# A change to a kernel

A Trainium2 kernel in raw Bass. Each change is traced through the code before it is run; then its result is given, and at the end why.

## The inputs

From the reference program:

~~~python
D_MODEL = 1024
BATCH = 1
SEQ = 512
DEPTH = 1
DA_HEADS = 8
DA_HEAD_DIM = 64
DA_V_DIM = 2 * DA_HEAD_DIM
DA_QK_WIDTH = DA_HEADS * 2 * DA_HEAD_DIM
DA_V_WIDTH = DA_HEADS * DA_V_DIM
DA_Q_BLOCK = 128
SSD_D_INNER = 2 * D_MODEL
SSD_HEAD_DIM = 64
SSD_HEADS = SSD_D_INNER // SSD_HEAD_DIM
SSD_GROUPS = 4
SSD_HEADS_PER_GROUP = SSD_HEADS // SSD_GROUPS
SSD_D_STATE = 128
SSD_BC_WIDTH = SSD_GROUPS * SSD_D_STATE
SSD_XBC_WIDTH = SSD_D_INNER + 2 * SSD_BC_WIDTH
SSD_CONV = 4
SSD_CHUNK = 256
DT_MIN = 0.001
DT_MAX = 0.1
N_BRANCHES = 2
IN_SPLITS = (DA_QK_WIDTH, DA_QK_WIDTH, DA_V_WIDTH, SSD_D_INNER, SSD_XBC_WIDTH, SSD_HEADS, N_BRANCHES * D_MODEL)
IN_WIDTH = sum(IN_SPLITS)
PEER_N_KEYS = 128
PEER_N_EXPERTS = PEER_N_KEYS * PEER_N_KEYS
PEER_HEADS = 8
PEER_TOPK = 16
PEER_QUERY_DIM = 256
PEER_HALF_DIM = PEER_QUERY_DIM // 2
PEER_TOKEN_BLOCK = 512
ALPHA = (2 * DEPTH) ** 0.25
BETA = (8 * DEPTH) ** -0.25
EPS = 1e-5
DEPTH_2 = 2
CHUNK = 64
N_MIXERS = 2
NEG = -1e30
def setup_inputs(seed=0):
    out = dict(first_inputs(seed))
    for name, value in second_inputs(seed + 1).items():
        if name != "x":
            out[name + "_2"] = value
    return out
def setup_inputs(seed=0):
    import zlib
    import numpy as np
    out = dict(_drawn_inputs(seed))
    spreads = {}
    factors = {'b_ada': 5.397,
     'conv_b': 8.0,
     'd_skip': 8.0,
     'ssd_norm_w': 6.539,
     'lambda_q1': 5.484,
     'lambda_k1': 8.0,
     'lambda_q2': 8.0,
     'lambda_k2': 8.0,
     'da_subln_w': 7.525,
     'rw_w2_2': 8.0,
     'rw_a0_2': 8.0,
     'rw_k_k_2': 8.0,
     'rw_k_a_2': 8.0,
     'rw_gn_w_2': 8.0,
     'rw_gn_b_2': 23.952,
     'ml_conv_b_2': 8.0,
     'ml_b_i_2': 64.0,
     'ml_hn_w_2': 8.0}
    for name, (base, spread) in spreads.items():
        noise = np.random.default_rng([zlib.crc32(name.encode()), seed]).standard_normal(out[name].shape)
        drawn = base * np.exp(spread * noise) if base else spread * noise
        out[name] = jnp.asarray(drawn.astype(out[name].dtype))
    for name, factor in factors.items():
        out[name] = (out[name] * factor).astype(out[name].dtype)
    return out
~~~

## The kernel

This version passes the check below. Parts that the changes do not touch are left out, as marked.

~~~python
from contextlib import ExitStack
import numpy as np
import concourse.bass as bass
from concourse import mybir
ALU = mybir.AluOpType
ACT = mybir.ActivationFunctionType
AX_X = mybir.AxisListType.X
F32 = mybir.dt.float32
F32R = mybir.dt.float32r
I32 = mybir.dt.int32
U32 = mybir.dt.uint32
P = 128
S = 512
D = 1024
KT = D // P
TB = S // P
# ... lines 17 to 24 left out
SSD_HEADS = 32
# ... lines 26 to 39 left out
def ds(start, n):
    return bass.ds(start, n)
class Chain:
    def __init__(self, eng, sem):
        self.eng, self.sem, self.n = eng, sem, 0
    def restart(self):
        self.eng.sem_clear(self.sem)
        self.n = 0
    def __call__(self, ins):
        ins.then_inc(self.sem, 1)
        self.n += 1
        self.eng.wait_ge(self.sem, self.n)
class Phase:
# ... lines 53 to 57 left out
    def sb(self, name, shape, dt=F32):
        return self.ctx.enter_context(self.nc.sbuf_tensor(f"{self.name}_{name}", shape, dt))
    def ps(self, name, shape, dt=F32):
        return self.ctx.enter_context(self.nc.psum_tensor(f"{self.name}_{name}", shape, dt))
    def sem(self, name):
        s = self.ctx.enter_context(self.nc.semaphore(f"{self.name}_{name}"))
        self.sems.append(s)
        return s
    def block(self):
        return self.nc.Block()
# ... lines 68 to 74 left out
        last = nc.tensor.matmul(out, w[:, k], x[:, k], start=(k == 0), stop=(k == n - 1))
# ... lines 76 to 80 left out
        last = nc.tensor.matmul(out, w[1][:, k], x[0][:, k], start=False, stop=(k == n - 1))
    return last
def w_tile(dram, t, n=1):
    return dram[ds(t, n)].rearrange("a p k n -> (a p) k n")
def tile_at(buf, t):
    return buf[:, ds(t, 1)].rearrange("p a n -> p (a n)")
def setup_phase(nc, io, C):
    with Phase(nc, "setup") as ph:
        loaded, made, chain_s, v_s = ph.sem("loaded"), ph.sem("made"), ph.sem("chain"), ph.sem("vchain")
# ... lines 90 to 98 left out
        ps = ph.ps("ps", [P, 2])
        lsum = ph.sem("lsum")
        with ph.block() as block:
            @block.sync
            def _(sp):
                sp.dma_start(C.X[:], io["x"]).then_inc(loaded, 16)
                sp.dma_start(C.vec[:], io["vec"]).then_inc(loaded, 16)
            @block.gpsimd
            def _(pool):
# ... lines 108 to 116 left out
                for h in range(2):
                    r = slice(64 * h, 64 * h + 64)
                    link(nc.gpsimd.affine_select(out=C.keep64[r], in_=C.ones[r, 0:64], compare_op=ALU.is_ge, fill=0.0,
# ... lines 120 to 132 left out
            def _(dve):
                link = Chain(dve, v_s)
# ... lines 135 to 146 left out
                dve.wait_ge(loaded, 32)
# ... lines 148 to 155 left out
            def _(pe):
                pe.wait_ge(made, 1)
                pe.wait_ge(lsum, 1)
                nc.tensor.matmul(ps[:], C.ones[:], lamp[:], start=True, stop=True).then_inc(lsum, 1)
            @block.scalar
            def _(act):
                act.wait_ge(lsum, 2)
# ... lines 163 to 234 stand in the diff
            @block.vector
            def _(dve):
                for k in range(KT):
                    nc.vector.tensor_scalar(C.H[:, k], C.X[:, k], C.m(layer, part + 1, k), C.m(layer, part, k),
                                            ALU.mult, ALU.add)
def norm_phase(nc, C, name, src, dst, groups, size, count, eps, weight=None, bias=None, center=False, mod=None,
               times=None):
    with Phase(nc, name) as ph:
        squared, summed, sqrt_in, rooted = (ph.sem(n) for n in ("squared", "summed", "sqrt_in", "rooted"))
        centered, averaged, chain_s = ph.sem("centered"), ph.sem("averaged"), ph.sem("chain")
        RING = 4
        sq = ph.sb("sq", [P, RING, S])
# ... lines 247 to 249 left out
        acc = ph.ps("acc", [P, 2, S])
        avg = ph.ps("avg", [P, S])
        tiles = groups * size
        with ph.block() as block:
            @block.tensor
            def _(pe):
                if center:
                    for t in range(tiles):
                        last = nc.tensor.matmul(avg[:], C.ones[:], src[:, t], start=(t == 0), stop=(t == tiles - 1))
                    last.then_inc(averaged, 1)
                for t in range(tiles):
                    g = t // size
                    pe.wait_ge(squared, t + 1)
                    if g >= 2:
                        pe.wait_ge(sqrt_in, g - 1)
                    nc.tensor.matmul(acc[:, g % 2], C.ones[:], sq[:, t % RING], start=(t % size == 0),
                                     stop=(t % size == size - 1)).then_inc(summed, 1)
            @block.scalar
            def _(act):
# ... lines 269 to 271 left out
                for t in range(tiles):
                    if center:
                        act.wait_ge(centered, t + 1)
                    if t >= RING:
                        act.wait_ge(summed, t - RING + 1)
                    nc.scalar.activation(sq[:, t % RING], src[:, t], ACT.Square).then_inc(squared, 1)
# ... lines 278 to 281 left out
            def _(dve):
# ... lines 283 to 289 left out
                def spread(g):
                    dve.wait_ge(rooted, g + 1)
                    link(nc.vector.reciprocal(inv[:, g % 2], var[:, g % 2]))
                    for t in range(g * size, g * size + size):
                        if weight is None:
                            ins = nc.vector.tensor_tensor(dst[:, t], src[:, t], inv[:, g % 2], ALU.mult)
                        else:
                            ins = nc.vector.scalar_tensor_tensor(out=dst[:, t], in0=src[:, t], scalar=weight(t),
# ... lines 298 to 303 left out
                        if mod is not None:
                            layer, part = mod
# ... lines 306 to 314 left out
def attention_phase(nc, io, C, out):
    with Phase(nc, "attn") as ph:
# ... lines 317 to 321 left out
        chain_s = ph.sem("chain")
# ... lines 323 to 328 left out
        at = ph.sb("at", [P, TB, S])
# ... lines 330 to 336 left out
            def _(sp):
                with sp.Fori(0, HEADS_DA) as i:
                    for n, t in enumerate((T_Q, T_K, T_V)):
                        sp.wait_ge(projected, 3 * i + 1)
                        sp.dma_start(w[:, n], w_tile(io["w_in"], i + t)).then_inc(w_loaded[n], 16)
# ... lines 342 to 474 left out
        loaded = [ph.sem(f"loaded{r}") for r in range(ring)]
        projected, kept, epi = ph.sem("projected"), ph.sem("kept"), ph.sem("epilogue")
        w = ph.sb("w", [P, ring, kt, P])
        extra = [ph.sb(n, shape) for n, shape in spaces]
        acc = ph.ps("acc", [P, ring, S])
        with ph.block() as block:
            @block.sync
            def _(sp):
                with sp.Fori(0, count // ring) as i:
                    for r in range(ring):
                        sp.wait_ge(projected, ring * i + r + 1)
                        sp.dma_start(w[:, r], w_tile(weights, i * ring + (first + r))).then_inc(loaded[r], 16)
            @block.tensor
            def _(pe):
                pe.sem_inc(projected, ring)
                with pe.Fori(0, count // ring) as i:
                    for r in range(ring):
                        pe.wait_ge(loaded[r], 16 * (i + 1))
                        pe.wait_ge(kept, ring * i + r + 1)
                        product(nc, acc[:, r], w[:, r], src, kt).then_inc(projected, 1)
# ... lines 495 to 503 left out
                def _(act):
                    keep(act, Chain(act, epi))
            else:
                @block.vector
                def _(dve):
                    keep(dve, Chain(dve, epi))
def conv_silu_front(nc, dve, link, u, x, taps, bias, col):
    link(nc.vector.tensor_scalar(x, u[:, 0:S], taps(0, col), bias(col), ALU.mult, ALU.add))
    for n in range(1, 4):
        ins = nc.vector.scalar_tensor_tensor(out=x, in0=u[:, n:n + S], scalar=taps(n, col), in1=x,
# ... lines 514 to 517 left out
CB_AT = [0, 512, 896, 1152]
# ... lines 519 to 521 left out
def ssd_setup_phase(nc, io, C, cb, cumc, dtc):
    with Phase(nc, "ssdset") as ph:
# ... lines 524 to 527 left out
        chain_s, chain2_s, zero_s = ph.sem("chain"), ph.sem("chain2"), ph.sem("zeroed")
# ... lines 529 to 533 left out
        t0, t1, dt, cum, one = (ph.sb(n, [32, S]) for n in ("t0", "t1", "dt", "cum", "one"))
# ... lines 535 to 540 left out
        with ph.block() as block:
            @block.sync
            def _(sp):
                sp.dma_start(wdt[:], io["w_dt"]).then_inc(dt_loaded, 16)
                with sp.Fori(0, TILES) as i:
                    sp.wait_ge(projected, i + 1)
                    sp.dma_start(w[:], w_tile(io["w_in"], i + T_B)).then_inc(w_loaded, 16)
                sp.wait_ge(cum_ready, 2)
                sp.dma_start(io["cum"], cum[:]).then_inc(stored, 16)
                sp.wait_ge(stored, 16)
# ... lines 551 to 592 left out
            def _(dve):
# ... lines 594 to 616 left out
                for n in range(SSD_GROUPS * TB):
                    g, sb = n // TB, n % TB
                    dve.wait_ge(cb_ready, n + 1)
                    at = CB_AT[sb]
# ... lines 621 to 627 left out
    for sb in range(TB):
        last = nc.vector.tensor_scalar(e[:, cb_slice(sb)], rows[:, sb * P:S], col(sb), 0.0, ALU.subtract, ALU.min)
    return last
def ssd_phase(nc, io, C, out, cb, cumc, dtc):
    with Phase(nc, "ssd") as ph:
# ... lines 633 to 637 left out
        chain_s = ph.sem("chain")
# ... lines 639 to 650 left out
        with ph.block() as block:
            @block.sync
            def _(sp):
                with sp.Fori(0, SSD_TILES) as i:
                    sp.wait_ge(projected, 2 * i + 1)
                    sp.dma_start(wx[:], w_tile(io["w_in"], i + T_XS)).then_inc(wx_loaded, 16)
                    sp.dma_start(wz[:], w_tile(io["w_in"], i + T_Z)).then_inc(wz_loaded, 16)
                    sp.wait_ge(shifted, 2 * i + 1)
                    for h in range(2):
                        sp.dma_start(rows[:, h], io["cum"][ds(2 * i + h, 1)].broadcast_to([P, S])
                                     ).then_inc(rows_loaded, 16)
# ... lines 662 to 691 left out
            def _(act):
# ... lines 693 to 695 left out
                with act.Fori(0, SSD_TILES) as i:
                    act.wait_ge(conv_done, i + 1)
                    act.wait_ge(projected, 2 * i + 2)
                    nc.scalar.activation(u[:, 3:], proj[:, 0], ACT.Copy).then_inc(kept, 1)
# ... lines 700 to 708 left out
                    nc.scalar.activation(xt[:], tp[:], ACT.Copy).then_inc(turn_kept, 1)
            @block.vector
            def _(dve):
# ... lines 712 to 714 left out
                link = Chain(dve, chain_s)
                with dve.Fori(0, SSD_GROUPS) as g:
                    with dve.Fori(0, 4) as j:
                        i = dve.snap(g * 4 + j)
                        link.restart()
# ... lines 720 to 724 left out
                        for h in range(2):
                            decay_weights(nc, dve, e[:, h], rows[:, h],
                                          lambda sb: cumc[:, sb, ds(2 * i + h, 1)]).then_inc(shifted, 1)
                        for h in range(2):
                            dve.wait_ge(exp_done, 2 * i + h + 1)
                            for sb in range(TB):
                                last = nc.vector.scalar_tensor_tensor(
                                    out=wt[:, h, cb_slice(sb)], in0=e[:, h, cb_slice(sb)],
                                    scalar=dtc[:, sb, ds(2 * i + h, 1)],
                                    in1=cb[:, ds(g, 1), cb_slice(sb)].rearrange("p a n -> p (a n)"),
                                    op0=ALU.mult, op1=ALU.mult)
                            last.then_inc(weighted, 1)
                        dve.wait_ge(y_ready, i + 1)
                        dve.wait_ge(x_ready, i + 2)
                        link(nc.vector.scalar_tensor_tensor(out=y[:], in0=x[:], scalar=C.v("d_skip", i), in1=yp[:],
                                                            op0=ALU.mult, op1=ALU.add))
                        dve.wait_ge(kept, 2 * i + 3)
                        link(nc.vector.tensor_tensor(tile_at(out, i), y[:], z[:], ALU.mult))
# ... lines 743 to 793 stand in the diff
        loaded = [ph.sem(f"loaded{r}") for r in range(SLOTS)]
        x_high, x_low, w_high, w_low, projected, kept, chain_s = (ph.sem(n) for n in (
            "x_high", "x_low", "w_high", "w_low", "projected", "kept", "chain"))
        if halves is None:
            xh, xl = ph.sb("xh", [P, kt, S], F32R), ph.sb("xl", [P, kt, S], F32R)
        else:
# ... lines 800 to 803 left out
        acc = ph.ps("acc", [P, SLOTS, S])
        COL = 48 * layer + 8 * part
        with ph.block() as block:
            @block.sync
            def _(sp):
                with sp.Fori(0, KT // SLOTS) as i:
                    for r in range(SLOTS):
                        sp.wait_ge(w_low, SLOTS * i + r + 1)
                        sp.dma_start(wf[:, r], w_tile(weights, SLOTS * i + r)).then_inc(loaded[r], 16)
            @block.gpsimd
            def _(pool):
                pool.sem_inc(w_low, SLOTS)
                with pool.Fori(0, KT // SLOTS) as i:
                    for r in range(SLOTS):
                        pool.wait_ge(w_high, SLOTS * i + r + 1)
                        nc.gpsimd.tensor_tensor(wl[:, r], wf[:, r], wh[:, r], ALU.subtract).then_inc(w_low, 1)
            @block.scalar
            def _(act):
                def w_highs(i, r):
                    act.wait_ge(loaded[r], 16 * (i + 1))
                    act.wait_ge(projected, SLOTS * i + r + 1)
                    nc.scalar.activation(wh[:, r], wf[:, r], ACT.Copy).then_inc(w_high, 1)
                for r in range(SLOTS):
                    w_highs(0, r)
                    if src is not None:
                        for k in range(r * kt // SLOTS, (r + 1) * kt // SLOTS):
                            nc.scalar.activation(xh[:, k], src[:, k], ACT.Copy).then_inc(x_high, 1)
# ... lines 831 to 864 left out
def first_block(nc, io, C):
# ... lines 866 to 868 left out
    with ExitStack() as ctx:
        def sb(name, shape):
            return ctx.enter_context(nc.sbuf_tensor(name, shape, F32))
# ... lines 872 to 880 left out
        mixed = sb("mixed", [P, KT, S])
# ... lines 882 to 886 left out
HEADS_PEER, TOPK = 8, 16
# ... lines 888 to 893 left out
def peer_select_phase(nc, io, C, sel):
    with Phase(nc, "select") as ph:
        w_loaded, keys_loaded = [ph.sem(f"w_loaded{n}") for n in range(2)], ph.sem("keys_loaded")
        names = ("projected", "q_kept", "scored", "score_kept", "selected", "turned", "turn_kept", "exp_in", "exp_out")
        (projected, q_kept, scored, score_kept, selected, turned, turn_kept, exp_in, exp_out) = (
            ph.sem(n) for n in names)
        chain_s = ph.sem("chain")
# ... lines 901 to 920 left out
        with ph.block() as block:
            @block.sync
            def _(sp):
                sp.dma_start(keys[:], io["keys"]).then_inc(keys_loaded, 16)
                with sp.Fori(0, HEADS_PEER) as i:
                    for j in range(2):
                        sp.wait_ge(projected, 2 * i + j + 1)
                        sp.dma_start(w[:, j], w_tile(io["w_query"], 2 * i + j)).then_inc(w_loaded[j], 16)
# ... lines 929 to 975 left out
            def _(dve):
# ... lines 977 to 979 left out
                with dve.Fori(0, HEADS_PEER) as i:
# ... lines 981 to 996 left out
                    at = ds(i * TOPK, TOPK)
# ... lines 998 to 1015 left out
            def _(act):
                for k in range(kt):
                    nc.scalar.activation(hi[:, k], src[:, k], ACT.Copy).then_inc(rounded, 1)
            @block.vector
            def _(dve):
                for k in range(kt):
                    dve.wait_ge(rounded, k + 1)
                    nc.vector.tensor_tensor(lo[:, k], src[:, k], hi[:, k], ALU.subtract)
def gates_phase(nc, io, C, sel):
    GROUP = 4
    SLOTS = 2
    with Phase(nc, "gates") as ph:
        names = ("rows_ready", "crossed", "gates_kept", "stored")
        rows_ready, crossed, gates_kept, stored = (ph.sem(n) for n in names)
        gates = ph.sb("gates", [P, 2, P, P])
# ... lines 1031 to 1049 left out
            def _(pe):
                with pe.Fori(0, TB * PASSES) as i:
                    for b in range(SLOTS):
                        pe.wait_ge(rows_ready, SLOTS * i + b + 1)
                        pe.wait_ge(gates_kept, SLOTS * i + b + 1)
                        for r in range(GROUP):
                            n = b * GROUP + r
                            last = nc.tensor.matmul(cross[:, b, r], second[:, n], first[:, n],
                                                    start=True, stop=True)
                        last.then_inc(crossed, 1)
# ... lines 1060 to 1072 left out
            def _(sp):
                for tb in range(TB):
                    sp.wait_ge(gates_kept, (tb + 1) * SLOTS * PASSES + SLOTS)
                    if tb:
                        sp.wait_ge(stored, 16 * tb)
                    sp.dma_start(io["gates"][:, :, tb * P:(tb + 1) * P].rearrange("i j t -> j i t"),
                                 gates[:, tb % 2]).then_inc(stored, 16)
                sp.wait_ge(stored, 16 * TB)
def experts_phase(nc, io, C):
    G = 2
    STEPS = P // G
    Y_BANKS = 4
    with ExitStack() as ctx:
# ... lines 1086 to 1088 left out
        ph = ctx.enter_context(Phase(nc, "experts"))
# ... lines 1090 to 1092 left out
        (u_high, u_low, v_high, v_low, u_used, gelu_done, weighted, w_high, w_low, summed, added) = (
            ph.sem(n) for n in names)
        chain_s = ph.sem("chain")
        u, uh, ul = ph.sb("u", [P, G, KT, P]), ph.sb("uh", [P, G, KT, P], F32R), ph.sb("ul", [P, G, KT, P], F32R)
        v, vh, vl = ph.sb("v", [P, G, D]), ph.sb("vh", [P, G, D], F32R), ph.sb("vl", [P, G, D], F32R)
        gates, act_sb, wts = ph.sb("gates", [P, G, S]), ph.sb("act", [P, G, S]), ph.sb("wts", [P, G, S])
# ... lines 1099 to 1102 left out
        with ph.block() as block:
# ... lines 1104 to 1167 left out
            def _(pe):
# ... lines 1169 to 1173 left out
                def add_values(i, slot):
                    pe.wait_ge(v_low, G * i + 2 * G)
                    pe.wait_ge(w_low, G * i + 2 * G)
                    for k in range(KT):
                        pe.wait_ge(added, KT * i + k + 1)
                        cols = slice(k * P, (k + 1) * P)
                        product3(nc, y[:, k % Y_BANKS], (vh[:, :, cols], vl[:, :, cols]),
                                 (wh[:, slot], wl[:, slot]), G).then_inc(summed, 1)
                pe.sem_inc(u_used, G)
                pe.sem_inc(summed, KT)
# ... lines 1184 to 1190 left out
                add_values(STEPS - 1, 1)
            @block.vector
            def _(dve):
                link = Chain(dve, chain_s)
                link(nc.vector.memset(total[:], 0.0))
                dve.sem_inc(weighted, G)
                dve.sem_inc(w_low, G)
                dve.sem_inc(added, Y_BANKS)
                def weights(i, slot):
                    for r in range(G):
# ... lines 1201 to 1203 left out
                        nc.vector.tensor_tensor(wts[:, r], act_sb[:, r], gates[:, r], ALU.mult).then_inc(weighted, 1)
# ... lines 1205 to 1208 left out
                def add(i):
                    for k in range(KT):
                        dve.wait_ge(summed, KT * i + k + 1 + KT)
                        nc.vector.tensor_tensor(total[:, k], total[:, k], y[:, k % Y_BANKS], ALU.add).then_inc(added, 1)
                weights(0, 0)
                with dve.Fori(0, STEPS // 2 - 1) as i:
# ... lines 1215 to 1217 left out
                weights(STEPS - 1, 1)
                add(STEPS - 2)
                add(STEPS - 1)
                dve.wait_ge(added, KT * STEPS + Y_BANKS)
# ... lines 1222 to 1226 left out
               bias=lambda t: C.v("ln2_b", t), center=True)
def peer_block(nc, io, C):
    with nc.sbuf_tensor("sel", [P, 3, S], F32) as sel:
        peer_select_phase(nc, io, C, sel)
        gates_phase(nc, io, C, sel)
    experts_phase(nc, io, C)
FF_TILES = 22
# ... lines 1234 to 1240 stand in the diff
        hid_l = ctx.enter_context(nc.sbuf_tensor(f"hid_l{layer}", [P, FF_TILES, S], F32R))
        with Phase(nc, f"up{layer}") as ph:
            BANKS, SLOTS = 4, 2
            loaded = [ph.sem(f"loaded{r}") for r in range(SLOTS)]
            (x_high, x_low, w_high, w_low, projected, silu_done, made, kept, hid_high) = (ph.sem(n) for n in (
                "x_high", "x_low", "w_high", "w_low", "projected", "silu_done", "made", "kept", "hid_high"))
            xh, xl = ph.sb("xh", [P, KT, S], F32R), ph.sb("xl", [P, KT, S], F32R)
# ... lines 1248 to 1250 left out
            acc = ph.ps("acc", [P, BANKS, S])
            ROUNDS = FF_TILES // 2
            with ph.block() as block:
                @block.sync
                def _(sp):
                    with sp.Fori(0, ROUNDS) as i:
                        for b in range(BANKS):
                            sp.wait_ge(w_low, BANKS * i + b + 1)
                            sp.dma_start(wf[:, b % SLOTS], w_tile(io["w_gu"], i * BANKS + (2 * FF_TILES * layer + b))
                                         ).then_inc(loaded[b % SLOTS], 16)
                @block.gpsimd
                def _(pool):
                    pool.sem_inc(w_low, SLOTS)
                    with pool.Fori(0, ROUNDS) as i:
                        for b in range(BANKS):
                            pool.wait_ge(w_high, BANKS * i + b + 1)
                            nc.gpsimd.tensor_tensor(wl[:, b % SLOTS], wf[:, b % SLOTS], wh[:, b % SLOTS], ALU.subtract
                                                    ).then_inc(w_low, 1)
                @block.tensor
                def _(pe):
                    pe.sem_inc(projected, SLOTS)
                    with pe.Fori(0, ROUNDS) as i:
                        for b in range(BANKS):
# ... lines 1274 to 1276 left out
                            for k in range(KT):
                                if b == 0:
                                    pe.wait_ge(x_low, k + 1)
                                nc.tensor.matmul(acc[:, b], wh[:, s, k], xh[:, k], start=(k == 0), stop=False)
                                nc.tensor.matmul(acc[:, b], wh[:, s, k], xl[:, k], start=False, stop=False)
                                last = nc.tensor.matmul(acc[:, b], wl[:, s, k], xh[:, k], start=False,
# ... lines 1283 to 1285 left out
                def _(act):
                    act.sem_inc(silu_done, 2)
                    def w_highs(i, b):
                        s = b % SLOTS
                        act.wait_ge(loaded[s], 32 * i + 16 * (b // SLOTS + 1))
                        act.wait_ge(projected, BANKS * i + b + 1)
                        nc.scalar.activation(wh[:, s], wf[:, s], ACT.Copy).then_inc(w_high, 1)
                    def silu(i, n):
                        act.wait_ge(projected, BANKS * i + 2 * n + 1 + SLOTS)
                        act.wait_ge(made, 2 * i + n + 1)
                        nc.scalar.activation(act_sb[:, n], acc[:, 2 * n], ACT.Silu).then_inc(silu_done, 1)
# ... lines 1297 to 1336 left out
def rwkv_project_phase(nc, io, C, rkv, wl, al, gl, gl2):
    with Phase(nc, "rwproj") as ph:
        loaded = [ph.sem(f"loaded{r}") for r in range(2)]
        small_loaded, mixed, projected, kept, small_done, part_done, diff_s = (ph.sem(n) for n in (
# ... lines 1341 to 1345 left out
        acc = ph.ps("acc", [P, 2, S])
# ... lines 1347 to 1350 left out
            def _(sp):
                sp.dma_start(ws[:], io["w_rw_small"]).then_inc(small_loaded, 16)
                with sp.Fori(0, 12) as i:
                    for r in range(2):
                        sp.wait_ge(projected, 2 * i + r + 1)
                        sp.dma_start(w[:, r], w_tile(io["w_rw"], 2 * i + r)).then_inc(loaded[r], 16)
# ... lines 1357 to 1416 left out
def rwkv_order():
    steps = [("at", "v"), ("akt", "v"), ("atm", "s"), ("bhm", "s"), ("khm", "s"), ("vtm", "s"), ("x0", "s")]
# ... lines 1419 to 1430 left out
def rwkv_heads_phase(nc, io, C, rkv, wl, al, gl, gl2):
    R = Rounds(rwkv_order())
    NR, NS, NV = len(R.order), R.counts["s"], R.counts["v"]
    BANKS = 5
    with Phase(nc, "rw") as ph:
# ... lines 1436 to 1439 left out
        chain_s, chain_p = ph.sem("chain"), ph.sem("pchain")
        w2, a2 = ph.sb("w2", [64, P]), ph.sb("a2", [64, P])
        g2, g2b = ph.sb("g2", [P, P]), ph.sb("g2b", [32, P])
        T = {n: ph.sb(n, [P, S]) for n in ("sgw", "a", "g", "kk0", "sq", "cum", "ce", "dc", "kk", "k2", "ka", "rt",
                                           "bon", "inv")}
        wc = ph.sb("wc", [P, CHUNKS])
        bd = {n: ph.sb(n, [P, CHUNKS, P]) for n in ("at", "bt", "kt", "bh", "kh")}
        vb = ph.sb("vb", [P, CHUNKS, P])
        M = {n: ph.sb("m_" + n, [P, CHUNKS, P]) for n in ("AT", "akt", "lev", "x", "y", "q")}
# ... lines 1449 to 1453 left out
        bank = ph.ps("bank", [P, BANKS, 4, P])
        side = ph.ps("side", [P, 3, S])
        def half(buf, q):
# ... lines 1457 to 1464 left out
            def _(sp):
                with sp.Fori(0, KT) as i:
                    sp.wait_ge(lora_done, 3 * i + 1)
                    for dst, src in ((w2, io["w2"][ds(i, 1)]), (a2, io["a2"][ds(i, 1)]),
                                     (g2, io["g2"][ds(i, 1), 0:P]), (g2b, io["g2"][ds(i, 1), P:160])):
                        sp.dma_start(dst[:], src.rearrange("a p n -> (a p) n")).then_inc(lora_loaded, 16)
# ... lines 1471 to 1559 left out
                    nc.tensor.matmul(side[:, 0], C.ones_bd[:], T["cum"][:], start=True, stop=True).then_inc(sums, 1)
# ... lines 1561 to 1612 left out
            def _(pool):
                for n, buf in enumerate([*bd.values(), vb]):
                    nc.gpsimd.memset(buf[:].rearrange("p a n -> p (a n)"), 0.0).then_inc(front_p, 1)
# ... lines 1616 to 1627 left out
                    link(nc.vector.tensor_tensor_scan(T["cum"][:], C.carry[:], T["sgw"][:], 0.0, ALU.mult, ALU.add))
# ... lines 1629 to 1704 left out
                    nc.vector.tensor_copy(T["cum"][:], side[:, 2]).then_inc(back_v, 1)
                    dve.wait_ge(back_v, 3 * i + 1)
                    dve.wait_ge(sums, 4 * i + 3)
                    nc.vector.scalar_tensor_tensor(out=T["cum"][:], in0=side[:, 0], scalar=-1.0 / CHUNK, in1=T["cum"][:],
                                                   op0=ALU.mult, op1=ALU.add).then_inc(back_v, 1)
# ... lines 1710 to 1715 left out
                    link(nc.vector.scalar_tensor_tensor(out=T["cum"][:], in0=T["cum"][:], scalar=C.v("gn_w", i),
                                                        in1=T["inv"][:], op0=ALU.mult, op1=ALU.mult))
                    link(nc.vector.scalar_tensor_tensor(out=T["cum"][:], in0=T["cum"][:], scalar=C.v("gn_b", i),
                                                        in1=T["bon"][:], op0=ALU.add, op1=ALU.add))
# ... lines 1720 to 1724 left out
        loaded, projected, bias_ready, capped, front, logged, rows_ready, em_s, turned, stored = (
            ph.sem(n) for n in names)
        chain_s = ph.sem("chain")
# ... lines 1728 to 1730 left out
        acc = ph.ps("acc", [P, 2, S])
# ... lines 1732 to 1734 left out
            def _(sp):
                sp.dma_start(w[:], io["w_ml_gates"]).then_inc(loaded, 16)
                sp.wait_ge(rows_ready, 2)
                sp.dma_start(io["stabilisers"][0], m[:]).then_inc(stored, 16)
                sp.wait_ge(em_s, 1)
                sp.dma_start(io["stabilisers"][1], em[:]).then_inc(stored, 16)
                sp.wait_ge(stored, 32)
            @block.tensor
            def _(pe):
                pe.wait_ge(loaded, 16)
                for n in range(2):
                    product(nc, acc[0:8, n], w[:, :, 8 * n:8 * n + 8], C.H, KT).then_inc(projected, 1)
                pe.wait_ge(rows_ready, 1)
                for tb in range(TB):
                    last = nc.tensor.transpose(tps[:, tb], ng[:, tb * P:(tb + 1) * P], C.ident[0:8, 0:8])
                last.then_inc(turned, 1)
# ... lines 1751 to 1789 left out
        loaded = [ph.sem(f"loaded{n}") for n in range(6)]
# ... lines 1791 to 1794 left out
        chain_s = ph.sem("chain")
# ... lines 1796 to 1809 left out
            def _(sp):
                with sp.Fori(0, PAIRS) as i:
                    for n, tile in enumerate((i, i + 4, 2 * i + 16, 2 * i + 17, 2 * i + 8, 2 * i + 9)):
                        sp.wait_ge(projected, 6 * i + n + 1)
                        sp.dma_start(w[:, n], w_tile(io["w_ml"], tile)).then_inc(loaded[n], 16)
                    sp.wait_ge(head_done, 2 * i + 1)
                    for h in range(2):
                        for n in range(2):
                            sp.dma_start(rows[:, 2 * h + n], io["stabilisers"][n, ds(2 * i + h, 1)].broadcast_to([P, S])
                                         ).then_inc(rows_loaded, 16)
# ... lines 1820 to 1935 left out
        def sb(name, shape):
            return ctx.enter_context(nc.sbuf_tensor(name, shape, F32))
# ... lines 1938 to 1946 left out
        def sb(name, shape):
            return ctx.enter_context(nc.sbuf_tensor(name, shape, F32))
        h, gate = sb("ml_h", [P, KT, S]), sb("ml_gate", [P, KT, S])
# ... lines 1950 to 1959 left out
        def sb(name, shape, dt=F32):
            return ctx.enter_context(nc.sbuf_tensor(name, shape, dt))
        self.X, self.H = sb("X", [P, KT, S]), sb("H", [P, KT, S])
        self.vec = sb("vec", [P, VEC_COLS])
        self.mod = sb("mod", [P, 144])
        self.csil = sb("csil", [P, 16])
        self.ones, self.ones_bd, self.ident = sb("ones", [P, P]), sb("ones_bd", [P, P]), sb("ident", [P, P])
# ... lines 1967 to 1971 left out
    def v(self, name, k=0, n=1):
        return self.vec[:, ds(VEC_AT[name] + k, n)]
    def m(self, layer, part, k):
        col = 48 * layer + 8 * part + k
# ... lines 1976 to 1978 left out
        C = Consts(nc, ctx)
# ... lines 1980 to 1985 left out
                def _(sp):
                    sp.dma_start(io["out"], C.H[:]).then_inc(stored, 16)
                    sp.wait_ge(stored, 16)
# ... lines 1989 to 1999 left out
        "w_ada": np.concatenate([tiles(w, 512) for w in (i["w_ada"][0], i["ada_w_2"][0], i["ada_w_2"][1])]),
# ... lines 2001 to 2059 left out
    io = {k: nc.dram_tensor(f"in_{k}", a.shape, mybir.dt.from_np(a.dtype), kind="ExternalInput").ap()
          for k, a in arrays.items()}
    io["out"] = nc.dram_tensor("out_x", (P, KT, S), F32, kind="ExternalOutput").ap()
    for name, shape in SCRATCH.items():
        io[name] = nc.dram_tensor(name, shape, F32).ap()
# ... lines 2065 to 2068 left out
~~~

## The check

Each version is built for the chip and then run in the instruction-level simulator with its race detector on. The run must end, and the outputs must be finite and agree with the reference within bounds. A version can fail by a data race, a semaphore race, a deadlock, NaN or inf, wrong values, a read of memory that it has not written, or a refusal by the build. The simulator fills memory that was never written with NaN and refuses most reads of bytes that still belong to an earlier tile.

## Change 1, to the kernel above

~~~diff
--- before.py
+++ after.py
@@ -163,72 +163,53 @@
                 nc.scalar.activation(lame[:], ps[:], ACT.Exp).then_inc(act_s, 1)
                 act.wait_ge(loaded, 32)
                 nc.scalar.activation(C.csil[:, 0:16], C.v("c", 0, 16), ACT.Silu)
+ADA_CHUNK, ADA_CHUNKS, ADA_FIRST = 512, 36, 4
+def ada_sums(nc, link, part, w, csil, weighted):
+    link(nc.vector.tensor_scalar(part, w[:, 0], csil[:, 0:1], None, ALU.mult))
+    for k in range(1, KT):
+        ins = nc.vector.scalar_tensor_tensor(out=part, in0=w[:, k], scalar=csil[:, k:k + 1], in1=part,
+                                             op0=ALU.mult, op1=ALU.add)
+        if k < KT - 1:
+            link(ins)
+        else:
+            ins.then_inc(weighted, 1)
 def ada_phase(nc, io, C):
-    RING, CHUNK, STEPS, FIRST = 3, 512, 36, 12
     with Phase(nc, "ada") as ph:
-        loaded = [ph.sem(f"loaded{r}") for r in range(RING)]
+        loaded = [ph.sem(f"loaded{r}") for r in range(ADA_FIRST)]
         weighted, summed, kept, chain_s = ph.sem("weighted"), ph.sem("summed"), ph.sem("kept"), ph.sem("chain")
         bias_s = ph.sem("biased")
-        w = ph.sb("w", [P, RING, KT, CHUNK])
-        part = ph.sb("part", [P, RING, CHUNK])
-        acc = ph.ps("acc", [P, RING, 512])
+        w = ph.sb("w", [P, ADA_FIRST, KT, ADA_CHUNK])
+        part = ph.sb("part", [P, ADA_FIRST, ADA_CHUNK])
+        acc = ph.ps("acc", [P, ADA_FIRST, 4])
         with ph.block() as block:
             @block.sync
             def _(sp):
-                with sp.Fori(0, STEPS // RING) as i:
-                    for r in range(RING):
-                        sp.wait_ge(weighted, RING * i + r + 1)
-                        sp.dma_start(w[:, r], w_tile(io["w_ada"], RING * i + r)).then_inc(loaded[r], 16)
+                for c in range(ADA_FIRST):
+                    sp.dma_start(w[:, c], w_tile(io["w_ada"], c)).then_inc(loaded[c], 16)
             @block.vector
             def _(dve):
                 link = Chain(dve, chain_s)
-                def steps(i, col):
-                    link.restart()
-                    for r in range(RING):
-                        dve.wait_ge(loaded[r], 16 * (i + 1))
-                        dve.wait_ge(summed, RING * i + r + 1)
-                        link(nc.vector.tensor_scalar(part[:, r], w[:, r, 0], C.csil[:, col:col + 1], None, ALU.mult))
-                        for k in range(1, KT):
-                            ins = nc.vector.scalar_tensor_tensor(out=part[:, r], in0=w[:, r, k],
-                                                                 scalar=C.csil[:, col + k:col + k + 1],
-                                                                 in1=part[:, r], op0=ALU.mult, op1=ALU.add)
-                            if k < KT - 1:
-                                link(ins)
-                            else:
-                                ins.then_inc(weighted, 1)
-                dve.sem_inc(weighted, RING)
-                with dve.Fori(0, FIRST // RING) as i:
-                    steps(i, 0)
-                with dve.Fori(FIRST // RING, STEPS // RING) as i:
-                    steps(i, 8)
+                for c in range(ADA_FIRST):
+                    dve.wait_ge(loaded[c], 16)
+                    ada_sums(nc, link, part[:, c], w[:, c], C.csil[:, 0:8], weighted)
+                dve.wait_ge(kept, ADA_FIRST)
+                nc.vector.tensor_tensor(C.mod[:, 0:16], C.mod[:, 0:16], C.v("b_ada", 0, 16), ALU.add
+                                        ).then_inc(bias_s, 1)
+                dve.wait_ge(bias_s, 1)
+                nc.vector.tensor_scalar(C.mod[:, 8:16], C.mod[:, 8:16], 1.0, None, ALU.add)
             @block.tensor
             def _(pe):
-                pe.sem_inc(summed, RING)
-                with pe.Fori(0, STEPS // RING) as i:
-                    for r in range(RING):
-                        pe.wait_ge(weighted, RING * i + r + 1 + RING)
-                        pe.wait_ge(kept, RING * i + r + 1)
-                        for n in range(CHUNK // P):
-                            last = nc.tensor.matmul(acc[:, r, n:n + 1], part[:, r, n * P:(n + 1) * P],
-                                                    C.ones[:, 0:1], start=True, stop=True)
-                        last.then_inc(summed, 1)
+                for c in range(ADA_FIRST):
+                    pe.wait_ge(weighted, c + 1)
+                    for n in range(4):
+                        last = nc.tensor.matmul(acc[:, c, n:n + 1], part[:, c, n * P:(n + 1) * P],
+                                                C.ones[:, 0:1], start=True, stop=True)
+                    last.then_inc(summed, 1)
             @block.scalar
             def _(act):
-                act.sem_inc(kept, RING)
-                with act.Fori(0, STEPS // RING) as i:
-                    for r in range(RING):
-                        act.wait_ge(summed, RING * i + r + 1 + RING)
-                        nc.scalar.activation(C.mod[:, ds((i * RING + r) * 4, 4)], acc[:, r, 0:4], ACT.Copy
-                                             ).then_inc(kept, 1)
-        with ph.block() as block:
-            @block.vector
-            def _(dve):
-                nc.vector.tensor_tensor(C.mod[:], C.mod[:], C.v("b_ada", 0, 144), ALU.add).then_inc(bias_s, 1)
-                dve.wait_ge(bias_s, 1)
-                for layer in range(3):
-                    for part_n in (1, 4):
-                        col = 48 * layer + 8 * part_n
-                        nc.vector.tensor_scalar(C.mod[:, col:col + 8], C.mod[:, col:col + 8], 1.0, None, ALU.add)
+                for c in range(ADA_FIRST):
+                    act.wait_ge(summed, c + 1)
+                    nc.scalar.activation(C.mod[:, 4 * c:4 * c + 4], acc[:, c], ACT.Copy).then_inc(kept, 1)
 def modulate_phase(nc, C, layer, part):
     with Phase(nc, f"modulate{layer}{part}") as ph:
         with ph.block() as block:
@@ -743,51 +724,120 @@
                         dve.sem_inc(tile_done, 1)
     norm_phase(nc, C, "ssdnorm", out, out, SSD_GROUPS, 4, 4 * P, EPS_LN, weight=lambda t: C.v("ssd_norm", t))
 def mix_phase(nc, io, C, attn, ssd, mixed):
+    RING = 3
+    REST = ADA_CHUNKS - ADA_FIRST
+    PER = REST // KT
     with Phase(nc, "mix") as ph:
         loaded = [ph.sem(f"loaded{n}") for n in range(4)]
-        projected, gated, kept, chain_s, done = (ph.sem(n) for n in ("projected", "gated", "kept", "chain", "done"))
+        projected, gated, kept, done = (ph.sem(n) for n in ("projected", "gated", "kept", "done"))
+        ada_loaded = [ph.sem(f"ada_loaded{r}") for r in range(RING)]
+        row_stored = [ph.sem(f"row_stored{r}") for r in range(2)]
+        weighted, summed, row_kept, mod_loaded, bias_s, chain_s = (ph.sem(n) for n in (
+            "weighted", "summed", "row_kept", "mod_loaded", "biased", "chain"))
         w = [ph.sb(f"w{n}", [P, kt, P]) for n, kt in enumerate((8, 8, 8, 16))]
         gate = ph.sb("gate", [P, 2, S])
         half = ph.sb("half", [P, 2, S])
+        aw = ph.sb("aw", [P, RING, KT, ADA_CHUNK])
+        part = ph.sb("part", [P, 2, ADA_CHUNK])
+        row = ph.sb("row", [1, 2, ADA_CHUNK])
         acc = ph.ps("acc", [P, 4, S])
+        racc = ph.ps("racc", [1, 2, ADA_CHUNK])
         sources = ((io["w_in"], T_GA, C.H, 8), (io["w_in"], T_GS, C.H, 8), (io["w_attn_branch"], 0, attn, 8),
                    (io["w_ssd_branch"], 0, ssd, 16))
         with ph.block() as block:
             @block.sync
             def _(sp):
-                with sp.Fori(0, KT) as i:
+                for i in range(KT):
                     for n, (weights, first, _, _) in enumerate(sources):
-                        sp.wait_ge(projected, 4 * i + n + 1)
+                        if i:
+                            sp.wait_ge(projected, 4 * (i - 1) + n + 1)
                         sp.dma_start(w[n][:], w_tile(weights, i + first)).then_inc(loaded[n], 16)
+            @block.gpsimd
+            def _(pool):
+                def load(c):
+                    if c >= RING:
+                        pool.wait_ge(weighted, c - RING + 1)
+                    pool.dma_start(aw[:, c % RING], w_tile(io["w_ada"], ADA_FIRST + c)
+                                   ).then_inc(ada_loaded[c % RING], 16)
+                for c in range(RING):
+                    load(c)
+                for c in range(REST):
+                    if c + RING < REST:
+                        load(c + RING)
+                    pool.wait_ge(row_kept, c + 1)
+                    pool.dma_start(io["mods"][c:c + 1], row[:, c % 2]).then_inc(row_stored[c % 2], 16)
+                    if c % PER == PER - 1:
+                        i = c // PER
+                        for r in range(2):
+                            pool.wait_ge(row_stored[r], 16 * PER // 2 * (i + 1))
+                        for m in range(PER):
+                            at = 4 * (ADA_FIRST + PER * i + m)
+                            pool.dma_start(C.mod[:, at:at + 4],
+                                           io["mods"][PER * i + m].rearrange("(n p) -> p n", p=P),
+                                           allow_slow_non_contiguous=True
+                                           ).then_inc(mod_loaded, 16)
             @block.tensor
             def _(pe):
-                pe.sem_inc(projected, 4)
-                with pe.Fori(0, KT) as i:
+                for i in range(KT):
                     for n, (_, _, src, kt) in enumerate(sources):
                         pe.wait_ge(loaded[n], 16 * (i + 1))
-                        pe.wait_ge(gated if n < 2 else kept, 2 * i + n % 2 + 1)
+                        if i:
+                            pe.wait_ge(gated if n < 2 else kept, 2 * (i - 1) + n % 2 + 1)
                         product(nc, acc[:, n], w[n], src, kt).then_inc(projected, 1)
+                        c = PER * i + n
+                        pe.wait_ge(weighted, c + 1)
+                        if c >= 2:
+                            pe.wait_ge(row_kept, c - 1)
+                        nc.tensor.matmul(racc[:, c % 2], C.ones[:, 0:1], part[:, c % 2], start=True, stop=True
+                                         ).then_inc(summed, 1)
             @block.scalar
             def _(act):
-                act.sem_inc(gated, 2)
-                with act.Fori(0, KT) as i:
-                    for n in range(2):
-                        act.wait_ge(projected, 4 * i + n + 5)
-                        act.wait_ge(kept, 2 * i + n + 1)
-                        nc.scalar.activation(gate[:, n], acc[:, n], ACT.Sigmoid).then_inc(gated, 1)
+                def keep_row(c):
+                    act.wait_ge(summed, c + 1)
+                    if c >= 2:
+                        act.wait_ge(row_stored[c % 2], 16 * (c // 2))
+                    nc.scalar.activation(row[:, c % 2], racc[:, c % 2], ACT.Copy).then_inc(row_kept, 1)
+                for i in range(KT):
+                    for n in range(PER):
+                        if n < 2:
+                            act.wait_ge(projected, 4 * i + n + 1)
+                            if i:
+                                act.wait_ge(kept, 2 * (i - 1) + n + 1)
+                            nc.scalar.activation(gate[:, n], acc[:, n], ACT.Sigmoid).then_inc(gated, 1)
+                        keep_row(PER * i + n)
             @block.vector
             def _(dve):
-                dve.sem_inc(done, 1)
-                dve.sem_inc(kept, 2)
-                with dve.Fori(0, KT) as i:
+                link = Chain(dve, chain_s)
+                def chunk(c):
+                    dve.wait_ge(ada_loaded[c % RING], 16 * (c // RING + 1))
+                    if c >= 2:
+                        dve.wait_ge(summed, c - 1)
+                    col = 0 if ADA_FIRST + c < 12 else 8
+                    ada_sums(nc, link, part[:, c % 2], aw[:, c % RING], C.csil[:, col:col + 8], weighted)
+                def mix(i):
                     for n in range(2):
-                        dve.wait_ge(projected, 4 * i + n + 7)
-                        dve.wait_ge(gated, 2 * i + n + 3)
-                        if n == 0:
-                            dve.wait_ge(done, i + 1)
+                        dve.wait_ge(projected, 4 * i + n + 3)
+                        dve.wait_ge(gated, 2 * i + n + 1)
+                        if n == 0 and i:
+                            dve.wait_ge(done, i)
                         nc.vector.tensor_tensor(half[:, n], gate[:, n], acc[:, 2 + n], ALU.mult).then_inc(kept, 1)
-                    dve.wait_ge(kept, 2 * i + 4)
-                    nc.vector.tensor_tensor(tile_at(mixed, i), half[:, 0], half[:, 1], ALU.add).then_inc(done, 1)
+                    dve.wait_ge(kept, 2 * i + 2)
+                    nc.vector.tensor_tensor(mixed[:, i], half[:, 0], half[:, 1], ALU.add).then_inc(done, 1)
+                for i in range(KT):
+                    for n in range(PER):
+                        chunk(PER * i + n)
+                        if i and n == 0:
+                            mix(i - 1)
+                mix(KT - 1)
+                dve.wait_ge(mod_loaded, 16 * REST)
+                nc.vector.tensor_tensor(C.mod[:, 16:144], C.mod[:, 16:144], C.v("b_ada", 16, 128), ALU.add
+                                        ).then_inc(bias_s, 1)
+                dve.wait_ge(bias_s, 1)
+                for layer in range(3):
+                    for part_n in (1, 4):
+                        if layer or part_n == 4:
+                            col = 48 * layer + 8 * part_n
+                            nc.vector.tensor_scalar(C.mod[:, col:col + 8], C.mod[:, col:col + 8], 1.0, None, ALU.add)
 def split_residual_phase(nc, C, name, weights, kt, layer, part, alpha, src=None, halves=None):
     SLOTS = 2
     with Phase(nc, name) as ph:
@@ -1234,7 +1284,7 @@
 CHUNK = 64
 CHUNKS = S // CHUNK
 DECAY = -float(np.exp(-0.5))
-SCRATCH = {"cum": (SSD_HEADS, S), "stabilisers": (2, 8, S), "gates": (P, P, S)}
+SCRATCH = {"mods": (ADA_CHUNKS - ADA_FIRST, ADA_CHUNK), "cum": (SSD_HEADS, S), "stabilisers": (2, 8, S), "gates": (P, P, S)}
 def swiglu_phases(nc, io, C, layer):
     with ExitStack() as ctx:
         hid_h = ctx.enter_context(nc.sbuf_tensor(f"hid_h{layer}", [P, FF_TILES, S], F32R))
~~~

### Trace

1. Hunks in diff order.
- `ada_phase`: 36 chunks in a ring of 3 become 4 straight-line chunks. `w` is [P,4,8,512], `part` [P,4,512], and PSUM `acc` shrinks from [P,3,512] to [P,4,4]. Bias and +1 now touch `C.mod[:, 0:16]` only. New helper `ada_sums`.
- `mix_phase`: loops unrolled and the `sem_inc` priming removed. 32 more ada chunks use `aw` (3 slots), `part` (2), `row` (2), PSUM `racc` [1,2,512], DRAM `mods`, and semaphores `ada_loaded`, `row_stored`, `weighted`, `summed`, `row_kept`, `mod_loaded`, `biased`.
- `SCRATCH`: adds `mods` of (32, 512).

2. `ada_sums` arithmetic. Op k=0 writes `part`, and k=1..7 accumulate in place. The first seven go through `link`, so each waits for its predecessor; the eighth increments `weighted`. Chunk c+1 writes another slot of `part`, so the unlinked eighth op is safe there. In `ada_phase`, `weighted` reaches 4. PE at c waits for c+1, exactly that chunk.

3. Does any removed priming leave a stale offset in `ada_phase`? `loaded[c]` is used once each, at 16. `summed` c+1 gates ACT and `kept` 4 gates the bias add. ACT writes columns 4c..4c+3, so 0..15 are written by then. The +1 follows `bias_s`. Columns 0..7 and 8..15 are what `C.m(layer, part)` gives for layer 0, parts 0 and 1. Counts agree.

4. Which bank does `acc` of `ada_phase` occupy? Before, each ring slot was 512 fp32, or 2048 bytes: one bank per slot. Now [P,4,4] is 16 fp32, 64 bytes per partition, so all four chunks lie in one 2 KiB bank on all four quadrants. The matmul of chunk c writes `acc[:, c, n:n + 1]`, and ACT reads `acc[:, c]`.

5. Does anything order ACT's read of chunk 0 against PE's matmuls of chunk 1? PE waits `pe.wait_ge(weighted, c + 1)`, which is 2 for c=1. DVE reaches 2 after `loaded[1]` and its own chain; it waits on `kept` only after the whole loop. ACT waits `summed` 1, then reads. PE has no wait on `kept`; the old `pe.wait_ge(kept, RING * i + r + 1)` went with the block. Thus the ACT read of `acc[:, 0]` and the PE write of `acc[:, 1]` have no ordering path. The same holds for pairs (1,2) and (2,3). The bytes are disjoint, but the Trainium skill's PSUM page says TensorE writing and ScalarE reading one bank × quadrant collide even at disjoint columns, and that PSUM must be guarded by bank.

6. How likely is an overlap in time? Between the two matmul groups DVE runs eight dependent 512-column ops, while ACT copies four columns. On a usual timeline the read ends first. That is timing, not an ordering edge, so a checker that follows semaphore edges by bank reports it, and one that needs actual overlap may not. Each matmul has `start=True` and accumulates nothing, so cleared bits in the shared bank change no value.

7. Weight ring in `mix_phase`. For c=3, `load(3)` waits `weighted` 1, which means chunk 0 has finished reading slot 0. DVE chunk 3 waits `ada_loaded[0]` 32. For c=31, slot 1: `load(31)` waits 29, chunk 28, also slot 1; DVE waits 16·11=176, the eleventh load of that slot (c=1,4,…,31). Each reload is issued after DVE consumed the prior wait, so no increments mix.

8. Row path. PE c=2 waits `row_kept` 1, so row 0 has left `racc[:, 0]`. ACT c=2 waits `row_stored[0]` 16, so row slot 0 is stored. DVE c=2 waits `summed` 1, so `part[:, 0]` is free. At c=31: `row_kept` 30, `row_stored[1]` 240 (15 stores of odd rows 1..29) and `summed` 30. Each slot of `racc` is a whole bank, and a next write to it follows `row_kept`. With `acc` that makes 4+2=6 banks.

9. Could Pool read `mods` before it is written? At c=3 it waits both `row_stored` at 32, two stores of each parity, then loads rows 0..3. Each full count means landed data. At i=7 it waits 256. Two stores of one parity cannot be in flight together, since ACT writes the slot again only after the previous store. `mod_loaded` is waited only at the full 512, so in-flight sharing is harmless. The matmul gives `row[j]` as the sum over partitions of `part[:, j]`, and `(n p) -> p n` puts j=128n+p at partition p, column n, as the old matmul did. Columns are 4(4+c), 16 to 143. The scatter is slow but addresses one element per position. Whether the builder takes `allow_slow_non_contiguous` is not shown.

10. Mix counts without priming. At i=1, n=0: SP waits `projected` 1, PE waits `gated` 1, PE n=2 waits `kept` 1. ACT waits `projected` 5 and `kept` 1. DVE `mix(0)` waits `projected` 3 and 4, `gated` 1 and 2, then `kept` 2; `mix(1)` also waits `done` 1. At i=7 PE n=3 waits `kept` 14. All match one increment per operation.

11. Does the interleave deadlock? DVE runs chunk 4, then `mix(0)`, then chunk 5. `mix(0)` needs products 3 and 4, and PE issued product 4 before its wait on chunk 3. Chunk 4 needs `summed` 3, which needs `row_kept` 1. ACT sigmoid (1,0) needs `kept` 1 from `mix(0)`, which waits only on round 0 results. PE (1,1) waits chunk 5, after `mix(0)`. Pool at c=0 loads chunk 3 after `weighted` 1. Every wait points backward, and from other engines the last `mix(7)` needs only round 7 sigmoids and products. No cycle.

12. Operands. Stationary `C.ones[:, 0:1]` with moving 512 columns gives [1,512], one bank. Pool touches no PSUM. The chunk selection `ADA_FIRST + c < 12` keeps column 0 for global chunks 4..11. The final +1 skips layer 0 part 1, already done. New `mix` buffers are 48+4+4=56 KiB; the whole SBUF total cannot be formed from the printed allocations. Consumers of the later `mod` columns in the left-out body of `first_block` cannot be traced.

13. Weighing. The `mix_phase` machinery closes on counts, addresses and progress. The one open defect is the shared bank in `ada_phase`: a PE write and an ACT read of one bank × quadrant, unordered, three pairs, early in the run. It would be reported as a data race of the PSUM bank kind. The doubt is whether the detector works by bank ordering or by bytes and actual overlap, since the byte ranges are disjoint and the timing gap is wide. Forecast: a PSUM bank conflict, with moderate confidence.

Verdict before the run: it fails with a data race (chance of passing: 45 in 100).

### Result

The version failed with a data race.

~~~text
PsumBankConflict: PSUM bank conflict (core 0): PE WRITE(ada_acc) and the earlier Activation READ(ada_acc) both use PSUM bank 0, partitions 0-31, and nothing orders them: the earlier instruction is Activation instruction #3 and engine PE is only synchronized with Activation instructions through #2.
Prior Instruction I-358 : ACT Activation wait:S[ada_summed]>=1 out=[dt.float32@mod_set:[[144, 128], [1, 4]]] in=[dt.float32@ada_acc_set:[[16, 128], [1, 4]], 0, 1, 0] func=ActivationFunctionType.Copy  update:S[ada_kept]++1
Current Instruction I-341 :  PE Matmult wait:S[ada_weighted]>=2 out=[dt.float32@ada_acc_set+4:[[16, 128], [1, 1]]] in=[dt.float32@ones_set:[[128, 128], [1, 1]], dt.float32@ada_part_set+512:[[2048, 128], [1, 128]]] start_tensor_calc=True stop_tensor_calc=True tile_size=(128, 128) tile_position=(0, 0) 
~~~

## Trying a fix

Step 5 found this. The earlier `Activation READ(ada_acc)` waits `ada_summed` >=1 (chunk 0); the current PE write at `ada_acc_set+4` waits only `ada_weighted` >=2 (chunk 1). The removed `kept` wait can return, unprimed: chunk c needs count c, which also orders pairs (1,2) and (2,3).

~~~diff
--- before.py
+++ after.py
@@ -202,4 +202,6 @@
                 for c in range(ADA_FIRST):
                     pe.wait_ge(weighted, c + 1)
+                    if c:
+                        pe.wait_ge(kept, c)
                     for n in range(4):
                         last = nc.tensor.matmul(acc[:, c, n:n + 1], part[:, c, n * P:(n + 1) * P],
~~~

PE now writes chunk c only after ACT has completed the copy of chunk c-1, so all three pairs in the bank are ordered. `kept` c needs only `summed` c, which PE gave earlier, so no cycle arises, and no memory is added. The remaining risk is `mix_phase`, which this failure may have hidden: its DMA ordering, or a left-out reader of `mod`. Its printed counts close, so a pass is likely. Chance of passing: 85 in 100.

The patched version stopped with an error in the simulator.

~~~text
RuntimeError: Attempt to update semaphore #188 mlgates_chain but it's being used by a software dma
~~~

### A second try, on top of the first

The run shows the bank fault gone and another that it hid. The message says that an instruction updates semaphore #188, `mlgates_chain`, while a software DMA still owns it. A DMA issued from Pool is software-generated (the Trainium skill's DMA page). Change 1 issues `ada_loaded`, `row_stored` and `mod_loaded` increments from `pool.dma_start`, while every other printed DMA uses `sp`. These semaphores belong to `Phase` "mix"; their numbers are released at its end, and #188 is likely one of those six, handed later to `mlgates`, where compute instructions update it. The allocator is not printed. Any of the six can meet this, so renaming cures nothing. The transfers must leave Pool for the hardware queues: weight chunks join SP, while row stores and `mods` loads go to ACT behind `row_kept`.

~~~diff
--- before.py
+++ after.py
@@ -755,28 +755,9 @@
                             sp.wait_ge(projected, 4 * (i - 1) + n + 1)
                         sp.dma_start(w[n][:], w_tile(weights, i + first)).then_inc(loaded[n], 16)
-            @block.gpsimd
-            def _(pool):
-                def load(c):
-                    if c >= RING:
-                        pool.wait_ge(weighted, c - RING + 1)
-                    pool.dma_start(aw[:, c % RING], w_tile(io["w_ada"], ADA_FIRST + c)
-                                   ).then_inc(ada_loaded[c % RING], 16)
-                for c in range(RING):
-                    load(c)
-                for c in range(REST):
-                    if c + RING < REST:
-                        load(c + RING)
-                    pool.wait_ge(row_kept, c + 1)
-                    pool.dma_start(io["mods"][c:c + 1], row[:, c % 2]).then_inc(row_stored[c % 2], 16)
-                    if c % PER == PER - 1:
-                        i = c // PER
-                        for r in range(2):
-                            pool.wait_ge(row_stored[r], 16 * PER // 2 * (i + 1))
-                        for m in range(PER):
-                            at = 4 * (ADA_FIRST + PER * i + m)
-                            pool.dma_start(C.mod[:, at:at + 4],
-                                           io["mods"][PER * i + m].rearrange("(n p) -> p n", p=P),
-                                           allow_slow_non_contiguous=True
-                                           ).then_inc(mod_loaded, 16)
+                        c = PER * i + n
+                        if c >= RING:
+                            sp.wait_ge(weighted, c - RING + 1)
+                        sp.dma_start(aw[:, c % RING], w_tile(io["w_ada"], ADA_FIRST + c)
+                                     ).then_inc(ada_loaded[c % RING], 16)
             @block.tensor
             def _(pe):
@@ -800,4 +781,16 @@
                         act.wait_ge(row_stored[c % 2], 16 * (c // 2))
                     nc.scalar.activation(row[:, c % 2], racc[:, c % 2], ACT.Copy).then_inc(row_kept, 1)
+                    act.wait_ge(row_kept, c + 1)
+                    act.dma_start(io["mods"][c:c + 1], row[:, c % 2]).then_inc(row_stored[c % 2], 16)
+                    if c % PER == PER - 1:
+                        j = c // PER
+                        for r in range(2):
+                            act.wait_ge(row_stored[r], 16 * PER // 2 * (j + 1))
+                        for m in range(PER):
+                            at = 4 * (ADA_FIRST + PER * j + m)
+                            act.dma_start(C.mod[:, at:at + 4],
+                                          io["mods"][PER * j + m].rearrange("(n p) -> p n", p=P),
+                                          allow_slow_non_contiguous=True
+                                          ).then_inc(mod_loaded, 16)
                 for i in range(KT):
                     for n in range(PER):
~~~

No printed DMA is left on Pool, so no released number stays tied to software. The counts are unchanged. The risk is a deadlock from merging. SP before chunk c waits `projected` c-3 and `weighted` c-2, which need only loads already issued. ACT waits on its own stores and copies. No space is added. A left-out software DMA, or a refusal of the 4-byte scatter on ACT's queue, would still fail the run. Chance of passing: 83 in 100.

The patched version passed the check.

The pass confirms both repairs together; the patched version was not run on a chip. Both faults are cured. PE now waits for ACT's copy before each next chunk; this orders six pairs, not "all three pairs". "The transfers must leave Pool" is too strong: semaphores held for the whole kernel would also do. The reuse of #188 was a guess at left-out lines. Given up is Pool's own queue: the loads of the attention and SSD weights now also stand behind `weighted` waits on SP. ACT already waited for the earlier store of a row slot; after every fourth chunk it now also waits until all row stores so far have landed.

## Why change 1 failed

Before the change, two things protected these lines: `acc = ph.ps("acc", [P, RING, 512])` gave each slot its own bank, and `pe.wait_ge(kept, RING * i + r + 1)` held PE until ACT had emptied a slot.

The deciding rule is the Trainium skill's PSUM page: two engines on one bank and quadrant need ordering, even at disjoint columns. On a chip the accesses would raise PSUM_COLLISION if they overlapped in time. The eight DVE operations per chunk make that improbable but do not exclude it; not run.

The second run adds a rule about semaphores that the simulator enforces: one that it holds to be in use by a software DMA may not be updated by a compute instruction. That this use outlasts the phase and follows the number into another phase is inferred, since the allocator is left out. The kernel as printed before the change issued its DMAs from `sp`.

The trace in hindsight. Steps 4 and 5 decided the first fault, but step 13's three pairs count only neighbouring chunks: ACT's read of chunk 0 is also unordered against PE's writes of chunks 2 and 3, and its read of chunk 1 against chunk 3, six pairs in all. The result settles the doubt of steps 6 and 13: the checker goes by bank and semaphore order, not by bytes or actual overlap.

The failing version was built before its run reported the race, which answers step 9's question whether the builder takes `allow_slow_non_contiguous`.

Step 13 called the shared bank the one open defect. The second run showed another: steps 7 to 9 counted the increments of Pool's DMAs but did not ask what becomes of their semaphores after the phase. The patched version moves those DMAs to SP and ACT, so its pass is no test of the Pool order traced in steps 7 and 9. Step 12 left the total space and later `C.mod` readers to lines left out.

To carry over. When a PSUM tile is shrunk or its reuse wait dropped, recount in bytes which slots now share a 2 KiB bank, and find a semaphore path from each reader to the next matmul into that bank. When a DMA moves to Pool, ask also who uses its semaphore after the phase ends.
